# A change to a kernel

A Trainium2 kernel in raw Bass. Each change is traced through the code before it is run; then its result is given, and at the end why.

## The inputs

From the reference program:

~~~python
D_MODEL = 2048
BATCH = 1
SEQ = 256
DEPTH = 1
HEAD_DIM = 128
N_MIX_HEADS = D_MODEL // HEAD_DIM
A_HEADS = N_MIX_HEADS // 4
B_HEADS = (N_MIX_HEADS - A_HEADS) // 2
C_HEADS = N_MIX_HEADS - A_HEADS - B_HEADS
A_DK = HEAD_DIM
A_DV = HEAD_DIM
A_W = A_HEADS * A_DK
B_W = B_HEADS * HEAD_DIM
C_W = C_HEADS * HEAD_DIM
MIX_W = A_W + B_W + C_W
IN_SPLITS = [A_W, A_W, A_W, A_W, B_W, B_W, B_W, B_HEADS, C_W, C_W, C_W]
IN_COLS = sum(IN_SPLITS)
A_CHUNK = 64
B_Q_BLOCK = 128
C_BLOCK = 256
C_TOPK = 3
C_Q_BLOCK = 64
D_FF = 5632
CONV_W = 3
PLE_DIM = 256
EPS = 1e-6
TINY = 1e-30
NEG = -1e30
MIX_WIDTH = D_MODEL
BLOCK = 128
SWA_HEADS = 16
SWA_KV_HEADS = 2
SWA_HEAD_DIM = 64
SWA_GROUP = SWA_HEADS // SWA_KV_HEADS
WINDOW = 128
REL_BUCKETS = 32
REL_MAX_DIST = 128
MLA_HEADS = 8
MLA_Q_RANK = 384
MLA_KV_RANK = 128
MLA_NOPE_DIM = 128
MLA_ROPE_DIM = 64
MLA_V_DIM = 128
MLA_QK_DIM = MLA_NOPE_DIM + MLA_ROPE_DIM
ROPE_THETA = 10000.0
D_FF_2 = 4 * D_MODEL
OFF_SWA_Q = 0
def setup_inputs(seed=0):
    out = dict(first_inputs(seed))
    for name, value in second_inputs(seed + 1).items():
        if name != "x":
            out[name + "_2"] = value
    return out
def setup_inputs(seed=0):
    import zlib
    import numpy as np
    out = dict(_drawn_inputs(seed))
    spreads = {}
    factors = {'attn_norm': 3.946,
     'fox_bf': 4.395,
     'hgrn_onorm': 8.0,
     'fox_qnorm': 8.0,
     'fox_knorm': 8.0,
     'moba_qnorm': 8.0,
     'moba_knorm': 8.0,
     'ffn_norm': 4.233,
     'conv_b': 8.0,
     'ple_norm': 64.0,
     'b_mod_2': 5.096,
     'attn_norm_g_2': 8.0,
     'swa_sinks_2': 200.0,
     'rel_bias_2': 12.301,
     'mla_q_norm_g_2': 31.587,
     'mla_kv_norm_g_2': 38.469,
     'mlp_norm_g_2': 22.836,
     'final_norm_g_2': 21.845}
    for name, (base, spread) in spreads.items():
        noise = np.random.default_rng([zlib.crc32(name.encode()), seed]).standard_normal(out[name].shape)
        drawn = base * np.exp(spread * noise) if base else spread * noise
        out[name] = __import__('jax').numpy.asarray(drawn.astype(out[name].dtype))
    for name, factor in factors.items():
        out[name] = (out[name] * factor).astype(out[name].dtype)
    return out
~~~

## The kernel

This version passes the check below. Parts that the changes do not touch are left out, as marked.

~~~python
from contextlib import ExitStack
import numpy as np
import concourse.bass as bass
from concourse import mybir
F32 = mybir.dt.float32
F32R = mybir.dt.float32r
ACT = mybir.ActivationFunctionType
ALU = mybir.AluOpType
AX = mybir.AxisListType
P = 128
T = 256
DM = 2048
KB = DM // P
# ... lines 14 to 18 left out
D_FF = 5632
# ... lines 20 to 27 left out
CH = 8
NC1 = D_FF // (CH * P)
CH_LAST = D_FF // P - CH * NC1
# ... lines 31 to 37 left out
KEY_HALVES = (0, 0, 1, 0, 1, 0, 1, 0, 1, 0)
# ... lines 39 to 63 left out
        before = dict(self.n)
# ... lines 65 to 77 left out
HA = timed((H_EXP, "exp_nf"), (H_EXP, "lb_exp"), (H_LN, "ln"), (H_SIGQ, "sig_q"), (H_V + 1, "vtok"),
           *[(H_LV + H_STEP * n + 1, f"exp{m}") for n, m in enumerate(LVL + [128])], (H_GATE, "sig_g"),
           (H_END, "at01"), (H_END + 1, "sq"), (H_END + 2, "rms"))
# ... lines 81 to 85 left out
def build(nc, a):
    ctx = ExitStack()
    with ctx:
        base = [16512]
        def at(name, shape, off_kb, dt=F32):
            return nc.alloc_sbuf_tensor_at(name, shape, dt, offset=base[0] + int(off_kb * 1024))
        def sem(name):
            return ctx.enter_context(nc.semaphore(name))
# ... lines 94 to 101 left out
        mix = at("mix", [P, KB, T], 128)
# ... lines 103 to 115 left out
        ones = at("ones", [P, P], 181.5)
# ... lines 117 to 128 left out
        sq = at("sq", [P, 2, 4, T], T0)
# ... lines 130 to 136 left out
        sqs = at("sqs", [P, 4, T], T0 + 15)
# ... lines 138 to 163 left out
        hs = at("hs", [P, CH, 2, T], 148, F32R)
        hs2 = [at("hs2a", [P, CH, 2, T], 64, F32R), at("hs2b", [P, CH, 2, T], 128, F32R)]
# ... lines 166 to 168 left out
        px = at("px", [P, 2, 2, T], 148 + 2 * CH_LAST, F32R)
# ... lines 170 to 173 left out
        PS = [ctx.enter_context(nc.psum_tensor(f"ps{i}", [P, 512], F32)) for i in range(8)]
        rel_dram = nc.dram_tensor("rel_rows", [SWA_H, 384], F32, kind="Internal").ap()
        c_dram = nc.dram_tensor("c_silu", [KB, P], F32, kind="Internal").ap()
        s_raw = [sem(f"raw_loaded{i}") for i in range(RAW)]
        s_round, s_split, s_used, s_evac = map(sem, ("hi_rounded", "lo_ready", "half_used", "block_taken"))
        s_modl = [sem(f"mod_loaded{i}") for i in range(MOD_SLOTS)]
        s_modu, s_mod = sem("mod_used"), sem("mod_ready")
        s_dch = sem("dve_chain")
        s_par, s_p, s_c, s_hm, s_cs, s_cact = map(sem, (
            "params_loaded", "p_loaded", "c_loaded", "hmask_loaded", "cossin_loaded", "c_exp_ready"))
        s_crow, s_cw, s_cb = map(sem, ("c_silu_ready", "c_silu_written", "c_spread"))
        s_x = [sem(f"x_loaded{g}") for g in range(4)]
# ... lines 186 to 191 stand in the diff
        s_ch, s_cl = sem("latent_hi_ready"), sem("latent_pair_ready")
        s_sq, s_sqh, s_sqs, s_ssq, s_rms, s_yn, s_yh, s_xs = map(sem, (
            "squares_ready", "squares_halved", "squares_added", "square_sums", "rms_ready", "normed",
            "x_hi_ready", "x_pair_ready"))
        s_ha, s_hv, s_hp = map(sem, ("hgrn_act", "hgrn_dve", "hgrn_pe"))
        s_hsq, s_hss, s_hrms, s_hr, s_hb, s_hn, s_qk = map(sem, (
            "head_squares", "head_square_sums", "head_rms", "head_rstd", "head_rstd_spread",
            "head_normed", "qk_ready"))
        s_vT, s_vt, s_fa, s_fv = map(sem, ("v_transposed", "v_tokens", "gate_act", "gate_dve"))
        s_sc, s_lg, s_nm, s_ex, s_pr, s_tr, s_pt, s_pv, s_oe = map(sem, (
            "scores_ready", "scores_taken", "neg_max_ready", "exp_ready", "probs_ready",
            "probs_transposed", "probsT_copied", "pv_ready", "out_taken"))
        s_rl, s_rp, s_rr, s_rw, s_rb = map(sem, (
            "rel_loaded", "rel_rows_psum", "rel_rows_sbuf", "rel_rows_written", "bias_loaded"))
        s_pm, s_kvr = map(sem, ("rope_swapped", "rope_done"))
        s_conv, s_gel, s_hy, s_hh, s_h = map(sem, ("conv_ready", "gelu_ready", "h_ready", "h_hi_ready", "h_pair_ready"))
        s_ps, s_pled = map(sem, ("ple_sigmoid", "ple_added"))
        s_lsq, s_rcol, s_rrow, s_yx = map(sem, ("last_squares", "root_by_token", "root_spread", "x_weighted"))
        s_fin, s_out = map(sem, ("final_ready", "out_stored"))
# ... lines 211 to 217 left out
        for name, nu, nb in (("A", U_A, 16), ("B", U_B, 19), ("C", U_C, 18), ("out", U_OUT, 16), ("outb", U_OUT, 16),
# ... lines 219 to 221 left out
                             ("out2", U_OUT, 16), ("out2b", U_OUT, 16), ("ffn2", U_FFN2, NC2 * (CH + KB))):
# ... lines 223 to 229 left out
        N_ATTN, N_FFN, N_PLE, N_ATTN2, N_MLP2, N_FINAL = range(6)
        XS = {}
        n = 0
        for name, k in (("attn", 16), ("mix", 16), ("ffn", 16), ("p", 2), ("ple", 16), ("attn2", 16),
                        ("mix2", 16), ("mlp2", 16), ("mlp2n", 16)):
            XS[name] = n
            n += k
        RSTD = {n: rstd_a if n == N_ATTN else rstd_b if n == N_ATTN2 else rstd for n in range(6)}
        def gemm_blocks(kind, h):
            if kind == "full":
                return [(0, [(t, 8 * h + t) for t in range(8)], h == 0, h == 1)]
            if kind == "eight":
                return [(h, [(t, t) for t in range(8)], True, True)]
            if kind == "quad":
                return [(2 * h + b, [(4 * b + k, k) for k in range(4)], True, True) for b in range(2)]
            raise ValueError(kind)
        NBLK = {"full": 1, "eight": 2, "quad": 4}
        XPAIR = [xs[:, k, :, :] for k in range(KB)]
# ... lines 248 to 251 left out
        XLAT = [xlat[:, k, :, :] for k in range(4)]
        XMIX = {"out": [xm[:, k, :, :] for k in range(KB // 2)] + XPAIR[8:16], "out2": XPAIR[8:16] + XPAIR[0:8]}
        SCALED = {"B": U_A, "C": U_A + U_B, "out": U_A + U_B + U_C,
                  "pleg": U_A + U_B + U_C + 2 * (D_FF // P)}
# ... lines 256 to 262 stand in the diff
        FOX_V, FOX_J, MOBA_N = 8, 13, 2 * U_C - 8
        MOBA_V = {30: 0, 34: 1}
        MIX_AT = 29
        MOBA_J = 1
# ... lines 267 to 273 stand in the diff
        normed_in = lambda u: share(KB, u, 3, 14)
        LATE_MODS = 18
        POOL_MODS = NMOD - LATE_MODS
# ... lines 277 to 289 left out
        def fox_job(h):
            sel = ident[0:B_H, h:h + 1]
            return dict(scores=lambda t: [(sec[:, S0 + h, qt(t)], sec[:, S0 + B_H + h, 0:keys(t)]),
                                          (sel.to_broadcast([B_H, P]), fnp[:, 1, 0:keys(t)])],
                        bias=causal, scale=1.0, slope=None, sink=None, row=lambda t: fqt[:, B_H * t + h:B_H * t + h + 1],
                        v=[vt[:, q, h * P:(h + 1) * P] for q in range(2)], rows=slice(0, P), out=mix[:, A_H + h, :])
        def moba_job(h):
            return dict(scores=lambda t: [(sec[:, S1 + h, qt(t)], sec[:, S1 + C_H + h, 0:keys(t)])],
                        bias=dist, scale=None, slope=SLOPES[h], sink=None,
                        v=[vt[:, q, h * P:(h + 1) * P] for q in range(2)], rows=slice(0, P), out=mix[:, A_H + B_H + h, :])
# ... lines 300 to 302 left out
        FIRST_KEY = KEY_HALVES.index(1)
# ... lines 304 to 308 left out
        def swa_job(h):
            r = slice(SWA_D * (h % 2), SWA_D * (h % 2) + SWA_D)
            kv = h % SWA_KV
            return dict(scores=lambda t: [(sec2[r, SWA_Q[h // 2], qt(t)], sec2[r, SWA_K, 0:keys(t)])],
                        bias=tbias[:, h, ::-1], scale=SWA_D ** -0.5, slope=None, sink=col("sink", h),
                        v=[vt[:, 0, q * P + kv * SWA_D:q * P + (kv + 1) * SWA_D] for q in range(2)],
                        rows=r, out=mix[r, h // 2, :])
        def mla_job(h):
            r = slice(MLA_R * (h % 2), MLA_R * (h % 2) + MLA_R)
            return dict(scores=lambda t: [(lat[:, QN + h, qt(t)], lat[:, KN + h, 0:keys(t)]),
                                          (lat[r, QR + h // 2, qt(t)], sec2[r, KR, 0:keys(t)])],
                        bias=causal, scale=(MLA_N + MLA_R) ** -0.5, slope=None, sink=None,
                        v=[vt[:, q, h * P:(h + 1) * P] for q in range(2)], rows=slice(0, P), out=mix[:, 8 + h, :])
        @block.sync
        def _(sp):
# ... lines 324 to 336 left out
            for dst, src in ((ident[:, :], a["ident"]), (dist[:, :], a["dist"]), (causal[:, :], a["causal"])):
                sp.dma_start(dst, src).then_inc(s_const, 16)
# ... lines 339 to 355 left out
        def _(pool):
# ... lines 357 to 374 left out
            pool.wait_ge(s_xs, XS["p"] + 2)
# ... lines 376 to 380 left out
            pool.wait_ge(s_rw, 16)
            pool.wait_ge(s_used, 2 * FIRST["in2"][0])
            for g in range(4):
# ... lines 384 to 390 stand in the diff
        @block.tensor
        def _(pe):
            c = Counts(pe, h=0, b=0, hp=0)
            def unit(kind, src, xwait=None, between=None, joined=False):
                for half in range(2):
                    if between:
                        between(half)
                    hh, b = c.n["h"], c.n["b"]
                    pe.wait_ge(s_split, c.val("h", hh + 1))
                    hi, lo = wh[:, hh % HS, :], wl[:, hh % HS, :]
                    for bi, tiles, first, last in gemm_blocks(kind, half):
                        if first and b + bi >= 4:
                            pe.wait_ge(s_evac, c.val("b", b + bi - 3))
                        out = PS[(b + bi) % 4]
                        for n, (t, k) in enumerate(tiles):
                            if xwait is not None and (half == 0 or kind == "full"):
                                pe.wait_ge(s_xs, xwait + k + 1)
                            w = slice(t * P, (t + 1) * P)
                            s, e = first and n == 0, last and n == len(tiles) - 1
                            xh, xl, pair = src[k][:, 0, :], src[k][:, 1, :], src[k].rearrange("p a t -> p (a t)")
                            if joined:
                                N = xh.shape[-1]
                                nc.tensor.matmul(out[:, 0:N], hi[:, w], xh, start=s, stop=False)
                                nc.tensor.matmul(out[:, 0:N], hi[:, w], xl, start=False, stop=False)
                                m = nc.tensor.matmul(out[:, 0:N], lo[:, w], xh, start=False, stop=e)
                            elif e and not s:
                                nc.tensor.matmul(out[:, 0:T], lo[:, w], xh, start=False, stop=False)
                                m = nc.tensor.matmul(out[:, :], hi[:, w], pair, start=False, stop=True)
                            else:
                                nc.tensor.matmul(out[:, :], hi[:, w], pair, start=s, stop=e)
                                m = nc.tensor.matmul(out[:, 0:T], lo[:, w], xh, start=False,
                                                     stop=e, skip_group_check=e)
# ... lines 423 to 434 stand in the diff
                    for j in (2 * i - 2, 2 * i - 1):
                        pe.wait_ge(s_hsq, 6 * m + j + 1)
                        for q in range(2):
# ... lines 438 to 494 left out
            def hgrn(i):
# ... lines 496 to 514 left out
                if i == H_END + 2:
                    pe.wait_ge(s_ha, HA["sq"])
# ... lines 517 to 525 left out
            def first_blocks():
                for h in range(2 * FIRST_BLOCKS):
                    q, t = divmod(h, FIRST_BLOCKS)
                    for g in ENTRY_SUMS.get(h, ()):
                        square_sums(N_ATTN, g)
# ... lines 531 to 534 left out
                    for g in range(2):
                        low = []
                        for k in range(4 * g, 4 * g + 4):
                            pair = XPAIR[8 * q + k]
                            if t == 0:
                                pe.wait_ge(s_xs, XS["attn"] + 8 * q + k + 1)
                            last = q == 1 and k == 7
                            high = lambda: nc.tensor.matmul(PS[t][:, :], hi[:, k * P:(k + 1) * P],
                                                            pair.rearrange("p a t -> p (a t)"),
                                                            start=q == 0 and k == 0, stop=last)
                            if last:
                                nc.tensor.matmul(PS[t][:, 0:T], lo[:, k * P:(k + 1) * P], pair[:, 0, :], start=False, stop=False)
# ... lines 547 to 551 left out
                            else:
                                m = nc.tensor.matmul(PS[t][:, 0:T], lo[:, k * P:(k + 1) * P], pair[:, 0, :], start=False, stop=False)
# ... lines 554 to 559 left out
                c.n["b"] += FIRST_BLOCKS
            pe.wait_ge(s_ones, 2)
            first_blocks()
            for u in range(FIRST_BLOCKS, U_A):
                unit("full", XPAIR, between=lambda q: hgrn(2 * u + q))
            for u in range(U_A, U_A + U_B):
                unit("full", XPAIR, between=lambda q: hgrn(2 * u + q))
# ... lines 567 to 594 left out
            for u in range(U_C):
                unit("full", XPAIR, between=lambda q: fox(2 * u + q))
            def moba(i):
                if i == 1:
                    pe.wait_ge(s_scl, SCALED["out"])
                    pe.wait_ge(s_vt, 4)
                    moba_v(2)
                for j in moba_steps(i):
# ... lines 603 to 615 stand in the diff
                for _ in range(KB // 2):
                    unit("eight", hpairs(buf))
            def ups(src, n=CH, name=None, late_sums=None, joined=False):
# ... lines 619 to 626 stand in the diff
                ups(XFFN)
                down(hs)
                ups(XFFN)
            ups(XFFN, CH_LAST)
            down(hs)
            ups(XFFN, CH_LAST)
            pe.wait_ge(s_xs, XS["p"] + 2)
# ... lines 634 to 645 left out
                            m = nc.tensor.matmul(out, lo, XP[k][:, 0, :], start=False, stop=k == 1)
                m.then_inc(s_used, 1)
                c.n["h"] += 1
                c.n["b"] += 2
# ... lines 650 to 668 stand in the diff
                    for t in range(2):
                        m = nc.tensor.transpose(PS[7][:, qt(t)], sec2[:, SWA_V, qt(t)], ident[:, :])
                    m.then_inc(s_vT, 1)
                if i == LAT + 1:
                    pe.wait_ge(s_hsq, 13)
                    pe.wait_ge(s_oe, J_SWA + SWA_EARLY - JOB_LAG)
                    for k in range(3):
                        m = nc.tensor.matmul(PS[7][:, 0:T], ones[:, :], hsq4[:, k, :], start=k == 0, stop=k == 2)
                    m.then_inc(s_hss, 1)
                    nc.tensor.matmul(PS[7][:, T:2 * T], ones[:, :], hsq4[:, 3, :], start=True, stop=True).then_inc(s_hss, 1)
# ... lines 679 to 687 left out
            for u in range(U_IN2):
                unit("full", XD, XS["attn2"] if u == 0 else None, lambda q: swa(2 * u + q), True)
            pe.wait_ge(s_cl, 3)
            for n in range(2 * (U_UQ + U_UKV)):
# ... lines 692 to 705 left out
                src = XLAT[3:4] if KEY_HALVES[n] else XLAT[0:3]
                for q in range(nb):
                    pe.wait_ge(s_evac, b + q - 3)
                    for r in range(2):
                        out = PS[(b + q) % 4][:, r * T:(r + 1) * T]
                        for k, pair in enumerate(src):
                            t = (2 * q + r) * len(src) + k
                            hi, lo = wh[:, hh % HS, t * P:(t + 1) * P], wl[:, hh % HS, t * P:(t + 1) * P]
                            nc.tensor.matmul(out, hi, pair[:, 0, :], start=k == 0, stop=False)
                            nc.tensor.matmul(out, hi, pair[:, 1, :], start=False, stop=False)
                            m = nc.tensor.matmul(out, lo, pair[:, 0, :], start=False, stop=k == len(src) - 1)
# ... lines 717 to 719 left out
            def mla(i):
                if i == 0:
                    pe.wait_ge(s_evac, FIRST["out2"][1])
                    pe.wait_ge(s_oe, J_MLA)
                if i < MLA_H // 2:
                    v_transposes(7, lat[:, VN:VN + MLA_H, :], i)
                for j in mla_steps(i):
# ... lines 727 to 733 stand in the diff
            pe.wait_ge(s_xs, XS["mlp2n"] + KB)
            for _ in range(NC2 // 2 - 1):
                for q in range(2):
                    down(hs2[q])
                    ups(XPAIR)
            down(hs2[0])
            c.n["hp"] += CH
            pe.wait_ge(s_h, c.n["hp"])
            def token_sums(src, first, last):
# ... lines 743 to 758 stand in the diff
            pe.wait_ge(s_rcol, 1)
            for t in range(2):
                m = nc.tensor.matmul(PS[6][:, qt(t)], rcol[:, t:t + 1].to_broadcast([P, P]), ident[:, :], start=True, stop=True)
            m.then_inc(s_rrow, 1)
        @block.scalar
        def _(act):
            c = Counts(act, h=0, b=0, t=0, g=0, y=0, k=0)
            def rnd(h):
                if h < 2 * UNITS:
# ... lines 768 to 770 left out
                    elif h == 2:
                        act.wait_ge(s_w2, 16)
                    elif h in (1, 3):
                        act.wait_ge(s_raw[u], 16)
                    elif h % 2 == 0:
# ... lines 776 to 781 left out
            def step(after=None, between=None, first=None, late=None):
                for q in range(2):
# ... lines 784 to 791 left out
                    if between:
                        between(q)
# ... lines 794 to 807 left out
            def latent_take(n):
                b, q = FIRST["uq"][1] + sum(LATENT_BANKS[:n]), LATENT_BANKS[n] - 1
                act.wait_ge(s_used, c.n["h"])
# ... lines 811 to 818 stand in the diff
                if r == 0 and 0 <= g < 3:
                    ready(g)
                    squares(n, g)
# ... lines 822 to 828 stand in the diff
                    nc.scalar.activation(XOF[name][k][:, 0, 0:T], x[:, k, :], ACT.Copy, scale=GAIN[name][:, k:k + 1]
                                         ).then_inc(s_yh, 1)
            def shift_hi(n, shift):
# ... lines 832 to 846 left out
            def head_norm(m, s0, i):
                if 0 <= i < 3:
                    for j in (2 * i, 2 * i + 1):
                        if j >= 2:
                            act.wait_ge(s_hss, 6 * m + j - 1)
                        nc.scalar.activation(hsq[:, j % 2, :], sec[:, s0 + 2 * j:s0 + 2 * j + 2, :]
                                             .rearrange("p a t -> p (a t)"), ACT.Square).then_inc(s_hsq, 1)
# ... lines 854 to 885 left out
            nc.scalar.activation(small[:, 36:37], ones[:, 0:1], ACT.Copy)
# ... lines 887 to 906 left out
            def hgrn(i):
# ... lines 908 to 936 left out
                if i == H_END + 1:
                    act.wait_ge(s_hp, HP["o"])
                    for g in range(2):
                        m = nc.scalar.activation(kq[:, 2 * g:2 * g + 2, :].rearrange("p a t -> p (a t)"),
                                                 PS[6 + g][:, :], ACT.Square)
# ... lines 942 to 946 left out
            for i in range(2 * FIRST_BLOCKS):
                if i > FIRST_BLOCKS:
# ... lines 949 to 952 left out
            for u in range(FIRST_BLOCKS, U_A):
                step(between=lambda q: hgrn(2 * u + q), first=low_half_a)
            for u in range(U_A, U_A + U_B):
                step(between=lambda q: hgrn(2 * u + q), first=low_half_a)
# ... lines 957 to 986 left out
            def moba(i):
# ... lines 988 to 997 left out
            def eights(phase, jobs_done, between, n, into_next, mixed, begin=None):
                for u in range(U_OUT):
                    step(between=lambda q: between(2 * u + q))
                act.wait_ge(s_oe, jobs_done)
                b = FIRST[phase][1] + KB
                def second(i):
                    if i:
                        act.wait_ge(s_evac, b + i)
                        hi_x(into_next, [i - 1])
                    early_squares(n, i, SQ_EIGHT, 4, lambda g: act.wait_ge(s_evac, b + 4 * g + 4))
                act.wait_ge(s_xs, XS[mixed] + 16)
                if begin:
                    begin()
                for u in range(U_OUT):
                    step(between=lambda q: second(2 * u + q))
                act.wait_ge(s_evac, b + KB)
                hi_x(into_next, [KB - 1])
                root_table()
                squares(n, 3)
# ... lines 1017 to 1059 left out
            for _ in range(NC1 - 1):
                c.n["k"] += 1
                gates(first=low_half, after=lambda: h_hi(hs, CH - 1))
                downs(lambda: tap(CH - 1), lambda: gelu(CH - 1))
                ups(hs)
            c.n["k"] += 1
            gates(CH_LAST, low_half, lambda: h_hi(hs, CH - 1))
            downs(lambda: tap(CH_LAST - 1), lambda: gelu(CH_LAST - 1))
            ups(hs, CH_LAST, last=hi_p)
            def proj_take(n):
                act.wait_ge(s_used, c.n["h"])
                act.wait_ge(s_evac, FIRST["plep"][1] + 2 * n)
                for q in range(2):
                    nc.scalar.activation(mix[:, 4 * n + 2 * q:4 * n + 2 * q + 2, :].rearrange("p a t -> p (a t)"),
                                         PS[(FIRST["plep"][1] + 2 * n + q) % 4][:, :], ACT.Copy).then_inc(s_evac, 1)
            low_half()
            for n in range(2 * U_PLEP):
# ... lines 1077 to 1079 left out
                if n == 0:
                    h_hi(hs, CH_LAST - 1)
# ... lines 1082 to 1084 left out
            def last_down(i):
# ... lines 1086 to 1088 left out
                early_squares(N_PLE, i, SQ_QUAD, 2, lambda g: act.wait_ge(s_evac, b + 4 * g + 4))
            for u in range(KB // 4):
                step(between=lambda q: last_down(2 * u + q))
            act.wait_ge(s_evac, b + KB)
            hi_x("ple", (KB - 2, KB - 1))
            squares(N_PLE, 3)
# ... lines 1095 to 1109 left out
            for j in range(U_PLEG):
                step((lambda: sigmoid(j - 1)) if j > 2 else (lambda: root(N_PLE)) if j == 2 else None,
                     lambda q: ((shifted(j) if q else None), rel_rows(2 * j + q),
                                early_squares(N_ATTN2, 2 * j + q, SQ_PLE, 8, lambda g: act.wait_ge(s_pled, 4 * g + 4))),
# ... lines 1114 to 1120 left out
            def swa(i):
# ... lines 1122 to 1134 left out
                for j in swa_steps(i):
                    job_step(J_SWA, swa_job, SWA_H, j)
                    k, r = divmod(j - JOB_LAG, 2)
                    if r and k >= 0:
                        act.wait_ge(s_oe, J_SWA + 2 * k + 2)
                        his("in2", XMIX["out2"][k:], [mix[:, k, :]])
                if i == LAT - 1:
                    act.wait_ge(s_evac, FIRST["in2"][1] + CKV + 1)
                    nc.scalar.activation(hsq4[:, :, :], sec2[:, CQ:CQ + 4, :], ACT.Square).then_inc(s_hsq, 1)
            for u in range(U_IN2):
                step((lambda: squares(N_ATTN2, 3), root_table, lambda: root(N_ATTN2))[u] if u < 3 else lambda: in2_bias(u - 1),
# ... lines 1146 to 1155 left out
            def mla(i):
# ... lines 1157 to 1160 left out
                for h in out_taken(mla_steps, i):
                    act.wait_ge(s_oe, J_MLA + h + 1)
                    his("out2", XMIX["out2"][8 + h:], [mix[:, 8 + h, :]])
            eights("out2", J_END, mla, N_MLP2, "mlp2", "mix2", lambda: shift_hi(1, SH2))
# ... lines 1165 to 1170 left out
            def relu2(n):
# ... lines 1172 to 1177 left out
                nc.scalar.activation(yf[:, y % 2, :], u, ACT.Square).then_inc(s_hy, 1)
                h_hi(hs2[n // CH], n % CH)
            for n in range(2 * CH):
                step((lambda: root(N_MLP2)) if n == 2 else (lambda: relu2(n - 1)) if n > 2 else None,
                     late=(lambda: (relu2(0), relu2(1))) if n == 2 else lambda: hi_normed(normed_in(n)))
            def ffn2_body(first):
                downs2(first)
                ups2(hs2[0])
                downs2(lambda: h_hi(hs2[0], CH - 1))
                ups2(hs2[1])
            ffn2_body(lambda: relu2(2 * CH - 1))
            for _ in range(NC2 // 2 - 2):
                ffn2_body(lambda: h_hi(hs2[1], CH - 1))
            downs2(lambda: h_hi(hs2[1], CH - 1))
            def weighted(k):
# ... lines 1193 to 1199 stand in the diff
                if i:
                    weighted(i - 1)
                early_squares(N_FINAL, i, SQ_EIGHT, 4, lambda g: act.wait_ge(s_evac, FIRST["end"][1] - KB + 4 * g + 4))
            act.wait_ge(s_used, 2 * (UNITS - KB // 2))
            for u in range(KB // 2):
# ... lines 1205 to 1211 stand in the diff
        @block.vector
        def _(dve):
            c = Counts(dve, h=0, b=0, c=0, m=0, g=0, y=0, l=0, t=0, k=0)
# ... lines 1215 to 1240 left out
            def take(dst):
                nc.vector.tensor_reduce(dst, bank()[:, :].rearrange("p (a t) -> p t a", a=2), AX.X, ALU.add
                                        ).then_inc(s_evac, 1)
            def take_scaled(dst, tmps, by):
# ... lines 1245 to 1247 left out
                nc.vector.tensor_tensor(tmp, bank()[:, 0:T], tmp, ALU.add).then_inc(s_evac, 1)
# ... lines 1249 to 1254 left out
            def add_joined(ks):
                for k in ks:
                    nc.vector.tensor_tensor(x[:, k, :], bank()[:, 0:T], x[:, k, :], ALU.add).then_inc(s_evac, 1)
                dve.wait_ge(s_evac, c.n["b"])
            def add_blocks(ks, gate=None):
                bs = [bank() for _ in ks]
                for q in range(2):
                    ins = []
                    for k, b in zip(ks, bs):
                        if gate is None:
                            ins.append(nc.vector.tensor_tensor(x[:, k, :], b[:, q * T:(q + 1) * T], x[:, k, :], ALU.add))
                        else:
                            ins.append(nc.vector.scalar_tensor_tensor(x[:, k, :], b[:, q * T:(q + 1) * T],
                                                                      gate[:, k:k + 1], x[:, k, :], ALU.mult, ALU.add))
# ... lines 1269 to 1273 left out
            def mods(n):
                for j in range(n):
                    m = c.n["m"]
                    dve.wait_ge(s_modl[m % 2], 16 * (m // 2 + 1))
                    nc.vector.tensor_tensor_reduce(out=modraw[:, m % 2, :], in0=modraw[:, m % 2, :],
                                                   in1=cb[:, (m % 2) * 1024:(m % 2 + 1) * 1024],
                                                   scale=1.0, scalar=0.0, op0=ALU.mult, op1=ALU.add,
                                                   accum_out=modp[:, m:m + 1]).then_inc(s_modu, 1)
                    c.n["m"] += 1
            def fulls(n, ev, nmod=lambda j: 0, between=lambda i: None, late=0, jobs=lambda i: None):
                for j in range(n):
                    half((lambda: ev(j - 1)) if j > late else None, after=lambda: between(2 * j), pre=lambda: jobs(2 * j))
                    half((lambda: [ev(k) for k in range(late)]) if late and j == late else None,
                         after=lambda: (between(2 * j + 1), mods(nmod(j))), pre=lambda: jobs(2 * j + 1))
                tail(lambda: ev(n - 1))
            def eights(phase, jobs_done, between, jobs, n, into_next, gate=None, begin=None):
                def second(i):
                    if i == 1 and begin:
                        begin()
                    if i:
                        lo_x(into_next, [i - 1])
                    early_adds(n, i, SQ_EIGHT + 1, 4)
                for part in range(2):
                    if part:
                        dve.wait_ge(s_oe, jobs_done)
                    for i in range(2 * U_OUT):
                        half((lambda: add_blocks([i - 1], gate)) if i else None,
                             after=lambda: (second(i) if part else between(i)), pre=None if part else lambda: jobs(i))
                    tail(lambda: add_blocks([KB - 1], gate))
                lo_x(into_next, [KB - 1])
                square_adds(n, 3)
            def lo_x(name, ks):
                for k in ks:
                    dve.wait_ge(s_yh, XS[name] + k + 1)
# ... lines 1308 to 1318 left out
            def lo(ready, pair, src, shift=None):
                dve.wait_ge(s_yh, ready + 1)
                hi = pair[:, 0, :].bitcast(F32)
                if shift is None:
                    m = nc.vector.tensor_tensor(pair[:, 1, :], src, hi, ALU.subtract)
                else:
# ... lines 1325 to 1337 stand in the diff
                    square_adds(n, g)
            def normed(ks):
                for k in ks:
                    if k >= 4:
                        dve.wait_ge(s_xs, XS["mlp2n"] + k - 3)
                    nc.vector.scalar_tensor_tensor(yn[:, k % 4, :], x[:, k, :], GAIN["mlp2"][:, k:k + 1], rstd[:, 0:T],
                                                   ALU.mult, ALU.mult).then_inc(s_yn, 1)
            def normed_lo(ks):
                for k in ks:
                    lo(XS["mlp2n"] + k, XPAIR[k], yn[:, k % 4, :], SH2[:, k:k + 1])
# ... lines 1348 to 1361 left out
            def job_step(j0, make, n, j):
                if j < n:
# ... lines 1364 to 1367 left out
                    for t in range(2):
                        s, b = PS[4 + J % 2][:, part(t)], d["bias"][:, T - keys(t):T]
                        if "row" in d:
                            m = nc.vector.scalar_tensor_tensor(prob[:, J % 3, part(t)], s, d["row"](t), b, ALU.add, ALU.add)
                        elif d["slope"] is None:
                            m = nc.vector.scalar_tensor_tensor(prob[:, J % 3, part(t)], s, d["scale"], b, ALU.mult, ALU.add)
                        else:
                            m = nc.vector.scalar_tensor_tensor(prob[:, J % 3, part(t)], b, d["slope"], s, ALU.mult, ALU.add)
# ... lines 1376 to 1384 left out
                if 0 < j <= n:
                    d, J = make(j - 1), j0 + j - 1
                    dve.wait_ge(s_ex, J + 1)
                    if d["sink"] is not None:
                        link(nc.vector.tensor_tensor(stat(J, 1), stat(J, 1), stat(J, 2), ALU.add))
# ... lines 1390 to 1394 left out
            nc.vector.memset(ones[:, :], 1.0).then_inc(s_ones, 1)
# ... lines 1396 to 1408 left out
            def entry(i):
# ... lines 1410 to 1413 left out
                if i == 5:
                    dve.wait_ge(s_cact, 1)
                    link(nc.vector.tensor_scalar(cexp[:, :], cexp[:, :], 1.0, None, ALU.add))
# ... lines 1417 to 1424 left out
            def decays(k):
# ... lines 1426 to 1435 left out
                mask = hmask[:, 0 if prev == 0 else 1 + LVL.index(prev), :].unsqueeze(1).to_broadcast([P, A_H, P])
# ... lines 1437 to 1448 left out
            mixf = mix[:, 0:4, :].rearrange("p h t -> p (h t)")
            def hgrn(i):
                k, r = divmod(i - H_LV, H_STEP)
                if i == H_EXP:
# ... lines 1453 to 1457 left out
                    link(nc.vector.tensor_scalar(oml, lbc, -1.0, 1.0, ALU.mult, ALU.add))
                    link(nc.vector.tensor_scalar(kk[:, :, :], kq[:, :, :], 1.0 / TINY, None, ALU.min))
                    link(nc.vector.tensor_scalar(kq[:, :, :], kk[:, :, :], 1.0, None, ALU.add))
                if i in H_REC:
                    n = 2 * H_REC.index(i)
                    link(nc.vector.reciprocal(kq[:, n:n + 2, :], kq[:, n:n + 2, :]))
                if i == H_KEY:
                    link(*[nc.vector.scalar_tensor_tensor(kk[:, h, :], kk[:, h, :], oml[:, h:h + 1], kq[:, h, :],
                                                          ALU.mult, ALU.mult) for h in range(A_H)])
                    link(*[nc.vector.tensor_scalar(kq[:, h, :], kq[:, h, :], oml[:, h:h + 1], lbc[:, h:h + 1],
                                                   ALU.mult, ALU.add) for h in range(A_H)])
# ... lines 1469 to 1471 left out
                if i == H_SCAN:
                    dve.wait_ge(s_ha, HA["ln"])
                    nc.vector.tensor_tensor(f4, f4, kq[:, :, :], ALU.add).then_inc(s_hv, 1)
# ... lines 1475 to 1534 left out
            def fox(i):
                head_norm(0, S0, gsc[:, 0:1], cols("fk"), i)
                if i == FOX_V:
                    nc.vector.tensor_scalar(z, z, cols("bf")[0:B_H, :], None, ALU.add).then_inc(s_fv, 1)
                if i == FOX_V + 2:
                    dve.wait_ge(s_fa, 2)
                    link(nc.vector.tensor_scalar(z, z, 0.0, None, ALU.min))
                    nc.vector.tensor_scalar(gtmp[:, :], gtmp[:, :], 1.0, None, ALU.add).then_inc(s_fv, 1)
# ... lines 1543 to 1562 left out
            def moba(i):
# ... lines 1564 to 1575 left out
            def conv(j):
# ... lines 1577 to 1580 left out
                nc.vector.scalar_tensor_tensor(cv[:, q, :], hg[:, q, 0:T], w(0), cv[:, q, :], ALU.mult, ALU.add).then_inc(s_conv, 1)
# ... lines 1582 to 1623 left out
            def lo_p():
                for k in range(2):
                    dve.wait_ge(s_yh, XS["p"] + k + 1)
# ... lines 1627 to 1659 left out
            def ple_add(j):
                dve.wait_ge(s_ps, j + 1)
                link(nc.vector.tensor_tensor(up[:, j % 2, :], yf[:, j % 2, :], mix[:, j, :], ALU.mult))
                nc.vector.tensor_tensor(x[:, j, :], x[:, j, :], up[:, j % 2, :], ALU.add).then_inc(s_pled, 1)
# ... lines 1664 to 1743 left out
            def rope(r):
                if 0 <= r < len(ROPE):
# ... lines 1746 to 1753 left out
                    nc.vector.tensor_tensor(b, rtmp[:, 0, :], rtmp[:, 1, :], ALU.add).then_inc(s_kvr, 1)
# ... lines 1755 to 1764 left out
            def mla(i):
# ... lines 1766 to 1768 left out
            dve.wait_ge(s_evac, FIRST["out2"][1])
# ... lines 1770 to 1813 left out
            dve.wait_ge(s_rms, N_FINAL + 1)
# ... lines 1815 to 1832 left out
    at = [0]
# ... lines 1834 to 1948 left out
~~~

## The check

Each version is built for the chip and then run in the instruction-level simulator with its race detector on. The run must end, and the outputs must be finite and agree with the reference within bounds. A version can fail by a data race, a semaphore race, a deadlock, NaN or inf, wrong values, a read of memory that it has not written, or a refusal by the build. The simulator fills memory that was never written with NaN and refuses most reads of bytes that still belong to an earlier tile. The race detector takes semaphore waits and drains, with what follows from them, as order. Queue order serves between TensorE's matmuls and transposes, except in the row-tile case below; on another engine it does not order a compute instruction's write after an earlier compute instruction's read, whatever the distance. It also counts as data races, when nothing orders them, two engines on one PSUM bank and 32-partition quadrant, reads included; two matmuls from different row tiles of one tiling mode into one bank and quadrant; and two Pool instructions in which different Q7 cores both read or both write the same 16 partitions, the cores being counted from each operand's start partition. A wait on an engine's compute instruction covers its earlier compute instructions. Most reads of SBUF or PSUM bytes last written under another tensor's name are refused, padding included.

## Change 1, to the kernel above

~~~diff
--- before.py
+++ after.py
@@ -186,6 +186,7 @@
         s_w0, s_const = sem("first_half_loaded"), sem("constants_loaded")
         s_hc, s_scl, s_tap = sem("low_half_copied"), sem("block_scaled"), sem("last_tap_ready")
         s_ones = sem("ones_ready")
+        s_sqr = sem("squares_merged")
         s_w2 = sem("third_half_loaded")
         s_pick, s_fT, s_fq = sem("selectors_ready"), sem("gate_sums_transposed"), sem("gate_sums_by_query")
         s_sh = sem("shift_split")
@@ -256,7 +257,7 @@
         SCALED["in2"] = SCALED["pleg"] + U_PLEG
         SCALED["ffn2"] = SCALED["in2"] + U_IN2
         hpairs = lambda buf, n=CH: [buf[:, j, :, :] for j in range(n)]
-        FIRST_BLOCKS, ENTRY_SUMS = 4, {5: (0, 1), 6: (2,), 7: (3,)}
+        FIRST_BLOCKS, ENTRY_SUMS = 4, {6: (0,), 7: (1,)}
         MOD_UNIT = 5
         JOB_LAG = 3
         LEVELS = LVL + [128]
@@ -267,7 +268,8 @@
         REL_AT, VT_AT, LAT, SWA_EARLY, SWA_J = 24, 8, 19, 6, 8
         MLA_J = 2
         SQ_EIGHT, SQ_QUAD, SQ_PLE = 5, 3, 10
-        SUM_EIGHT, SUM_QUAD, SUM_PLE = (9, 13), (7,), (14, 22, 30)
+        SUM_PLE = 30
+        summed_to = lambda n, i: sqs[:, 2 * (n % 2) + i, :]
         def share(n, i, first, end):
             i, m = i - first, end - first
             return range(n * i // m, n * (i + 1) // m) if 0 <= i < m else ()
@@ -384,7 +386,7 @@
                 src = bass.AP(tensor=rel_dram.tensor, offset=g * 4 * 384, ap=[[1, P], [384, 4], [1, T]])
                 pool.dma_start(tbias[:, 4 * g:4 * g + 4, :], src).then_inc(s_rb, 16)
             mod_loads(POOL_MODS + MOD_SLOTS, POOL_MODS + 8)
-            pool.wait_ge(s_ssq, 4 * N_ATTN2 + 4)
+            pool.wait_ge(s_ssq, 2 * N_ATTN2 + 2)
             pool.dma_start(cossin[:, :, :], a["cossin"]).then_inc(s_cs, 16)
             pool.dma_start(perm[:, :], a["perm"]).then_inc(s_cs, 16)
             mod_loads(POOL_MODS + 8, NMOD)
@@ -423,12 +425,9 @@
                     m.then_inc(s_used, 1)
                     c.n["h"] += 1
                 c.n["b"] += NBLK[kind]
-            def square_sums(n, g):
-                pe.wait_ge(s_sqs, 4 * n + g + 1)
-                nc.tensor.matmul(PS[4][:, 0:T], ones[:, :], sqs[:, g, :], start=g == 0, stop=g == 3).then_inc(s_ssq, 1)
-            def early_sums(n, i, at):
-                if i in at:
-                    square_sums(n, at.index(i))
+            def square_sums(n, i):
+                pe.wait_ge(s_sqs, 2 * n + i + 1)
+                nc.tensor.matmul(PS[4][:, 0:T], ones[:, :], summed_to(n, i), start=i == 0, stop=i == 1).then_inc(s_ssq, 1)
             def head_norm(m, i):
                 if 1 <= i < 4:
                     pe.wait_ge(s_pick, 3)
@@ -603,13 +602,12 @@
                     if j == 0:
                         pe.wait_ge(s_hn, 12)
                     job_step(J_MOBA, moba_job, C_H, j)
-            def eights(name, src, between, n):
+            def eights(name, src, between):
                 for u in range(U_OUT):
                     unit("eight", src[0:8], XS[name] if u == 0 else None, lambda q: between(2 * u + q))
                 for u in range(U_OUT):
-                    unit("eight", src[8:16], XS[name] + 8 if u == 0 else None,
-                         lambda q: early_sums(n, 2 * u + q, SUM_EIGHT))
-            eights("mix", XMIX["out"], moba, N_FFN)
+                    unit("eight", src[8:16], XS[name] + 8 if u == 0 else None)
+            eights("mix", XMIX["out"], moba)
             def down(buf):
                 c.n["hp"] += CH
                 pe.wait_ge(s_h, c.val("hp", c.n["hp"]))
@@ -619,8 +617,8 @@
                 for j in range(n):
                     unit("full", src, XS[name] if name and j == 0 else None, joined=joined)
                     if j == 1 and late_sums is not None:
-                        square_sums(late_sums, 2)
-                        square_sums(late_sums, 3)
+                        square_sums(late_sums, 0)
+                        square_sums(late_sums, 1)
             ups(XFFN, name="ffn", late_sums=N_FFN)
             ups(XFFN)
             for _ in range(NC1 - 1):
@@ -650,19 +648,20 @@
             pe.wait_ge(s_h, CH * NC1 + CH_LAST)
             c.n["hp"] += CH_LAST
             for u in range(KB // 4):
-                unit("quad", hpairs(hs, CH_LAST), between=lambda q: early_sums(N_PLE, 2 * u + q, SUM_QUAD), joined=True)
+                unit("quad", hpairs(hs, CH_LAST), joined=True)
             def pleg(i):
-                early_sums(N_ATTN2, i, SUM_PLE)
+                if i == SUM_PLE:
+                    square_sums(N_ATTN2, 0)
                 if i == REL_AT:
                     pe.wait_ge(s_rl, 32)
                     nc.tensor.matmul(PS[5][0:SWA_H, 0:384], relb[:, :], oneh[:, :], start=True, stop=True).then_inc(s_rp, 1)
             for u in range(U_PLEG):
                 unit("full", XPAIR, XS["ple"] if u == 0 else None, lambda q: pleg(2 * u + q))
-                for g in ((1, 2), (3,))[u] if u < 2 else ():
-                    square_sums(N_PLE, g)
+                if u < 2:
+                    square_sums(N_PLE, u)
             def swa(i):
                 if i == 4:
-                    square_sums(N_ATTN2, 3)
+                    square_sums(N_ATTN2, 1)
                 if i == VT_AT:
                     pe.wait_ge(s_rr, 1)
                     pe.wait_ge(s_evac, FIRST["in2"][1] + SWA_V + 1)
@@ -727,7 +726,7 @@
                     if j == 0:
                         pe.wait_ge(s_kvr, len(ROPE))
                     job_step(J_MLA, mla_job, MLA_H, j)
-            eights("mix2", XMIX["out2"], mla, N_MLP2)
+            eights("mix2", XMIX["out2"], mla)
             pe.wait_ge(s_sh, 4)
             ups(XD, name="mlp2", late_sums=N_MLP2, joined=True)
             ups(XD, joined=True)
@@ -743,16 +742,11 @@
                 for t in range(2):
                     m = nc.tensor.matmul(PS[4 + t][:, 0:1], src[:, qt(t)], ones[:, 0:1], start=first, stop=last)
                 m.then_inc(s_ssq, 1)
-            def final_sums(i):
-                if i in SUM_EIGHT:
-                    g = SUM_EIGHT.index(i)
-                    pe.wait_ge(s_sqs, 4 * N_FINAL + g + 1)
-                    token_sums(sqs[:, g, :], g == 0, False)
             for u in range(KB // 2):
-                unit("eight", hpairs(hs2[1]), between=lambda q: final_sums(2 * u + q))
+                unit("eight", hpairs(hs2[1]))
             assert c.n["h"] == 2 * UNITS and c.n["b"] == FIRST["end"][1]
-            pe.wait_ge(s_sqs, 4 * N_FINAL + 3)
-            token_sums(sqs[:, 2, :], False, False)
+            pe.wait_ge(s_sqs, 2 * N_FINAL + 1)
+            token_sums(summed_to(N_FINAL, 0), True, False)
             for k in range(4):
                 pe.wait_ge(s_lsq, k + 1)
                 token_sums(sq[:, 1, k, :], False, k == 3)
@@ -811,8 +805,10 @@
                 act.wait_ge(s_evac, b + q)
                 nc.scalar.activation(LATENT_DST[n][q], PS[(b + q) % 4][:, :], ACT.Copy).then_inc(s_evac, 1)
             def squares(n, g):
-                if 4 * n + g >= 2:
-                    act.wait_ge(s_sqs, 4 * n + g - 1)
+                if g >= 2:
+                    act.wait_ge(s_sqr, 2 * n + g - 1)
+                elif n:
+                    act.wait_ge(s_sqs, 2 * n - 1 + g)
                 nc.scalar.activation(sq[:, g % 2, :, :], x[:, 4 * g:4 * g + 4, :], ACT.Square).then_inc(s_sq, 1)
             def early_squares(n, i, first, every, ready):
                 g, r = divmod(i - first, every)
@@ -822,7 +818,7 @@
             def root_table():
                 nc.scalar.activation(small[:, 36:37], col("eps"), ACT.Sqrt)
             def root(n):
-                act.wait_ge(s_ssq, 4 * n + 4)
+                act.wait_ge(s_ssq, 2 * n + 2)
                 nc.scalar.activation(RSTD[n][:, 0:T], PS[4][:, 0:T], ACT.Sqrt, scale=1.0 / DM, bias=col("eps")).then_inc(s_rms, 1)
             def hi_x(name, ks):
                 for k in ks:
@@ -1193,7 +1189,7 @@
                 act.wait_ge(s_evac, FIRST["end"][1] - KB + k + 1)
                 if k >= KB - 4:
                     if k == KB - 4:
-                        act.wait_ge(s_sqs, 4 * N_FINAL + 2)
+                        act.wait_ge(s_sqr, 2 * N_FINAL + 2)
                     nc.scalar.activation(sq[:, 1, k - KB + 4, :], x[:, k, :], ACT.Square).then_inc(s_lsq, 1)
                 nc.scalar.activation(y[:, k, :], x[:, k, :], ACT.Copy, scale=cols("final")[:, k:k + 1]).then_inc(s_yx, 1)
             def final(i):
@@ -1205,7 +1201,7 @@
                 step(between=lambda q: final(2 * u + q))
             root_table()
             weighted(KB - 1)
-            act.wait_ge(s_ssq, 4 * N_FINAL + 7)
+            act.wait_ge(s_ssq, 2 * N_FINAL + 5)
             for t in range(2):
                 m = nc.scalar.activation(rcol[:, t:t + 1], PS[4 + t][:, 0:1], ACT.Sqrt, scale=1.0 / DM, bias=col("eps"))
             m.then_inc(s_rms, 1)
@@ -1325,13 +1321,17 @@
                     m = nc.vector.scalar_tensor_tensor(pair[:, 1, :], src, shift, hi, ALU.add, ALU.subtract)
                 m.then_inc(s_xs, 1)
             def square_adds(n, g):
-                q = g % 2
+                pair, other = sq[:, g % 2, 0:2, :], sq[:, 1 - g % 2, 0:2, :]
                 dve.wait_ge(s_sq, 4 * n + g + 1)
-                nc.vector.tensor_tensor(sq[:, q, 0:2, :], sq[:, q, 0:2, :], sq[:, q, 2:4, :], ALU.add).then_inc(s_sqh, 1)
+                nc.vector.tensor_tensor(pair, pair, sq[:, g % 2, 2:4, :], ALU.add).then_inc(s_sqh, 1)
                 dve.wait_ge(s_sqh, 4 * n + g + 1)
-                if n:
-                    dve.wait_ge(s_ssq, 4 * n + g - 3)
-                nc.vector.tensor_tensor(sqs[:, g, :], sq[:, q, 0, :], sq[:, q, 1, :], ALU.add).then_inc(s_sqs, 1)
+                if g in (1, 2):
+                    nc.vector.tensor_tensor(pair, pair, other, ALU.add).then_inc(s_sqr, 1)
+                    dve.wait_ge(s_sqr, 2 * n + g)
+                if g >= 2:
+                    if n >= 2:
+                        dve.wait_ge(s_ssq, 2 * n + g - 5)
+                    nc.vector.tensor_tensor(summed_to(n, g - 2), pair[:, 0, :], pair[:, 1, :], ALU.add).then_inc(s_sqs, 1)
             def early_adds(n, i, first, every):
                 g, r = divmod(i - first, every)
                 if r == 0 and 0 <= g < 3:
~~~

### Trace

1. Diff, hunk by hunk.
 - New semaphore `s_sqr`.
 - `ENTRY_SUMS` becomes {6: (0,), 7: (1,)}.
 - `SUM_EIGHT` and `SUM_QUAD` go; `SUM_PLE = 30`; `summed_to(n, i)` is `sqs` slot 2*(n%2)+i.
 - Pool waits `s_ssq` at 2*N_ATTN2+2.
 - PE `square_sums`: two matmuls per norm into PS[4], and `early_sums` goes.
 - PE `eights`, `ups`, quad, `pleg`, `swa`: sums moved or renumbered.
 - PE final: the `final_sums` hook goes; one `token_sums` on slot 2 with start True.
 - ACT `squares`: waits move to `s_sqr`/`s_sqs`.
 - ACT `root`, `weighted` and the last `s_ssq` wait are renumbered; `weighted` now waits on `s_sqr`.
 - DVE `square_adds`: group sums are folded together in `sq`, and `sqs` is written only for g = 2 and 3.

2. DVE `square_adds`, one norm n by hand.
 - g=0: `sq[0][0:2] += sq[0][2:4]`, `s_sqh` reaches 4n+1. Nothing else.
 - g=1: `sq[1]` is halved, then `pair += other` adds `sq[0][0:2]`, `s_sqr` reaches 2n+1 and is awaited.
 - g=2: `sq[0]` is halved, then `sq[1][0:2]` is added, `s_sqr` reaches 2n+2 and is awaited; slot 0 is written, `s_sqs` reaches 2n+1.
 - g=3: `sq[1]` is halved, slot 1 is written, `s_sqs` reaches 2n+2.
 Slot 0 covers groups 0 to 2 and slot 1 covers group 3, so the total is right. Each DVE read after a DVE write has a wait on `s_sqh` or `s_sqr`, which the Trainium skill's VectorE page asks for, since the drain alone does not make such a read safe. All operands are fp32 in SBUF at partition 0, legal for `tensor_tensor`.

3. Does ACT overwrite `sq` too early?
 - `squares(n,2)` rewrites `sq[0]`, last read by the g=1 merge; it waits `s_sqr` at 2n+1.
 - `squares(n,3)` rewrites `sq[1]`, last read by the g=2 merge; it waits 2n+2.
 - `squares(n,0)` waits `s_sqs` at 2n-1, which is the previous norm's slot 0 write; `squares(n,1)` waits 2n, its slot 1 write.
 - For n=0 and g<2 there is no earlier reader of the group.
 All are covered by `act.wait_ge(s_sqr, 2 * n + g - 1)` and `act.wait_ge(s_sqs, 2 * n - 1 + g)`.

4. Slots of `sqs`. Norms 0 and 1 use slots 0,1 and 2,3 for the first time. Norm 2, g=2 waits `s_ssq` at 1 and g=3 at 2, which are norm 0's sums. Norm 5, g=2 waits 7, which is norm 3's first sum on slot 2. The reuse is closed by `dve.wait_ge(s_ssq, 2 * n + g - 5)`.

5. PE sums and PS[4]. The group opens at `start=i == 0` and ends at `i == 1`, with `s_sqs` at 2n+1 and 2n+2.
 - Entry: half 6 takes sum 0 and half 7 sum 1; `first_blocks` writes only PS[0] to PS[3].
 - FFN and MLP2: both come after `ups` unit 1.
 - PLE: after units 0 and 1.
 - ATTN2: sum 0 at `pleg` 30 and sum 1 at `swa` 4, before `SWA_J = 8`.
 Could the opening matmul hit `root(n-1)` still reading PS[4]? `s_sqs` at 2n+1 follows `s_sq` from `squares(n,2)`, an ACT instruction later than that read, so the wait covers it. `root` waits 2n+2; Pool waits 8 for N_ATTN2 = 3. Both match two increments per norm.

6. Do the stronger ACT waits cross the DVE order in `eights`? ACT squares run at i = 5, 9, 13 and DVE adds at 6, 10, 14.
 - ACT at 13 waits `s_sqr` 2n+1, from DVE at 10, fed by ACT at 9.
 - `squares(n,3)` after the loop waits 2n+2, from DVE at 14, fed by ACT at 13.
 Each wait looks back to work that ACT has already issued. In the PLE and quad phases the DVE call sites are left out, so their exact places are not judged.

7. The final norm, N_FINAL = 5. Counts on PE: slot 0 is awaited at `s_sqs` 11, one `token_sums` plus four gives `s_ssq` 10+5 = 15, and ACT waits `2 * N_FINAL + 5` = 15. The counts agree.

8. `weighted` in the final phase. `weighted(12)` is the case `k == KB - 4`, and now has `act.wait_ge(s_sqr, 2 * N_FINAL + 2)`, that is 12. Where does increment 12 come from? Norms 0 to 4 give 10; norm 5 g=1 gives 11; norm 5 g=2 gives 12.

9. What feeds norm 5 g=2? DVE first runs `dve.wait_ge(s_sq, 4 * n + g + 1)`, with value 23. Norms 0 to 4 give 20 squares, and groups 0 and 1 of norm 5 give 22. The 23rd comes from ACT's `squares(5, 2)`.

10. When does ACT issue `squares(5, 2)`? `final(i)` runs `if i: weighted(i - 1)` first and then `early_squares(N_FINAL, i, SQ_EIGHT, 4, ...)`. With `SQ_EIGHT = 5`:
 - i=5: `weighted(4)`, then g=0.
 - i=9: `weighted(8)`, then g=1.
 - i=13: `weighted(12)`, then g=2.
 At i=13 ACT stands in `weighted(12)` waiting for `s_sqr` 12. The instruction that lets DVE make it 12 is the next square on the same ACT stream.

11. Can anything else raise the count? The only printed `s_sqr` increment is in `square_adds` for g in (1, 2), and the only printed `s_sq` increment is in `squares`. The old wait was `4 * N_FINAL + 2` on `s_sqs`, met by DVE's g=1 add, fed by ACT at i=9, so it could pass. The new one cannot: ACT holds at 11 of 12, DVE holds at 22 of 23. The loop does reach i=13, since `KB // 2` = 8 units give i = 0 to 15.

12. The remaining places show nothing earlier: the data order in `sq` and `sqs` is closed by waits, PS[4] is ordered, and memory is written before it is read. The cycle ACT (`weighted(12)` before `squares(5,2)`) to DVE (g=2 merge) and back is independent of timing. The forecast is a run that goes through the network up to the last norm and then never ends.

Verdict before the run: it deadlocks (chance of passing: 3 in 100).

### Result

The version deadlocked.

~~~text
DeadlockException: Deadlock detected!
simulate(): machine quiescent with 44 timeline(s) still parked — deadlock:
  core 0 I-15390: parked on SemWait { wait: SyncWait { sync_type: semaphore, id: 142, ant_name: Some("squares_added"), wait_mode: sem_ge_imm, wait_value: Some(11), wait_reg: None }, receive_overhead_ns: 29 }
  core 0 I-19212: parked on SemWait { wait: SyncWait { sync_type: semaphore, id: 132, ant_name: Some("squares_merged"), wait_mode: sem_ge_imm, wait_value: Some(12), wait_reg: None }, receive_overhead_ns: 8 }
[cut]
~~~

## Trying a fix

Step 10 found this cycle. The `squares_merged` wait for 12 is `weighted(12)` on ACT, ahead of the `squares(5, 2)` that feeds it; the `squares_added` wait for 11 is PE's before `token_sums`. Issuing the square first breaks the cycle and keeps the wait guarding `sq[1]`.

~~~diff
--- before.py
+++ after.py
@@ -1194,7 +1194,7 @@
                 nc.scalar.activation(y[:, k, :], x[:, k, :], ACT.Copy, scale=cols("final")[:, k:k + 1]).then_inc(s_yx, 1)
             def final(i):
+                early_squares(N_FINAL, i, SQ_EIGHT, 4, lambda g: act.wait_ge(s_evac, FIRST["end"][1] - KB + 4 * g + 4))
                 if i:
                     weighted(i - 1)
-                early_squares(N_FINAL, i, SQ_EIGHT, 4, lambda g: act.wait_ge(s_evac, FIRST["end"][1] - KB + 4 * g + 4))
             act.wait_ge(s_used, 2 * (UNITS - KB // 2))
             for u in range(KB // 2):
~~~

At i=13 the square needs only `s_sqr` 11 and the twelfth evacuation, so DVE can merge group 2 and release `weighted(12)`. PE already stands past its last unit, so no weight half still waits for ACT. The counts and the order among the `weighted` calls stay. The remaining risk is the left-out DVE place of the last merge, or a race in the changed sums that the deadlock hid. Chance of passing: 86 in 100.

The patched version passed the check.

The run confirms that the order of the two calls was the fault and bears out the counts; the patched version was not run on a chip. The patch cures the cycle and takes nothing of the change back. At i = 13 ACT still stands in `weighted(12)` until DVE has merged group 2, but the square that feeds the merge is now issued before that wait. DVE's call sites in this phase are left out; that the merge is reached there rests on the run.

## Why change 1 failed

A wait may only ask for a count whose feeding instructions do not sit behind it on the same queue. Before the change, the last DVE read of `sq[:, 1]` before `weighted(12)` was the g = 1 add, whose square came from i = 9, so order and progress agreed. Now the g = 2 merge reads it too, which makes the later count right.

The code decides this, and a chip would hang too: the Trainium skill makes ScalarE's queue strict FIFO and lists unsatisfiable waits as a hang cause. Not run on a chip.

The trace in hindsight. The forecast was right, and steps 8 to 11 decided it. Step 6 left the PLE and quad call sites of DVE unjudged because they are left out; the patched version keeps them and completes, so no deadlock lies there in the simulator. Steps 3 to 5, on `sq`, `sqs` and PS[4], are likewise borne out by that version. The trace named no second fault, and the run showed none.

To carry over. When a change moves a wait to a later event, follow that event back through the other engines and check that the instruction feeding it is not issued after the wait on the same queue, above all where a loop body calls the waiting step before the producing one.
